# Transformer-style block with attention, memory, MLP, state-space mixing and expert retrieval

A Trainium2 kernel in Tile, and a series of changes to it. Each change is traced through the code, then its result is given.

The kernel carries 256 tokens in two 128-row tiles `xt` through an attention and convolution mixer, a memory cross-attention, an MLP, a state-space mixer over four groups `g`, and a routed expert lookup. Weights arrive as a list of 1024-column units: `load_raw` moves two of them per DMA into tag `raw`, `convert` splits each into a high and a low part, and every `unit` call takes the next one, so `_layout` has to list units in the order of use. `mm3` builds a product from three matmuls over the split parts into PSUM, where tags `mm` and `y` own four banks each. In the `g` loop the four `ys` banks accumulate over all passes and are added to `xt` after it. A tile takes a slot of its tag at its first write and returns it after its last access, and the semaphores are generated from the recorded reads and writes.

## The inputs

The reference program's inputs, by name, type and shape:

~~~text
x: float32 [1, 256, 1024]
mem: float32 [1, 256, 1024]
norm_mix_pre: float32 [1, 1024]
norm_mix_post: float32 [1, 1024]
w_in: float32 [1, 1024, 2568]
b_forget: float32 [1, 8]
conv_w: float32 [1, 31, 512]
conv_b: float32 [1, 512]
conv_ln_g: float32 [1, 512]
conv_ln_b: float32 [1, 512]
w_out: float32 [1, 1024, 1024]
norm_mem_pre: float32 [1, 1024]
norm_mem_post: float32 [1, 1024]
norm_memkv: float32 [1, 1024]
w_mq: float32 [1, 1024, 512]
w_mk: float32 [1, 1024, 512]
w_mv: float32 [1, 1024, 512]
w_mo: float32 [1, 512, 1024]
norm_mlp_pre: float32 [1, 1024]
norm_mlp_post: float32 [1, 1024]
w_up: float32 [1, 1024, 4096]
w_down: float32 [1, 4096, 1024]
meta_tokens_2: float32 [16, 1024]
g_mix_2: float32 [1, 1024]
w_in_2: float32 [1, 1024, 5656]
conv_ssd_w_2: float32 [1, 4, 2560]
conv_ssd_b_2: float32 [1, 2560]
dt_bias_2: float32 [1, 24]
a_log_2: float32 [1, 24]
d_skip_2: float32 [1, 24]
ssd_norm_w_2: float32 [1, 1536]
conv_sc_w_2: float32 [1, 3, 512]
w_out_2: float32 [1, 2048, 1024]
g_ffn_2: float32 [1, 1024]
w_q_2: float32 [1, 1024, 2048]
sub_keys_2: float32 [1, 8, 2, 128, 128]
expert_u_2: float32 [1, 16384, 1024]
expert_v_2: float32 [1, 16384, 1024]
g_final_2: float32 [1024]
~~~

## The kernel

This version passes the check below.

~~~python
from contextlib import ExitStack
import numpy as np
import concourse.bass as bass
import concourse.bacc as bacc
import concourse.tile as tile
from concourse import mybir
from concourse.bass_utils import run_bass_kernel_spmd
F32 = mybir.dt.float32
F32R = mybir.dt.float32r
BF = mybir.dt.bfloat16
I32 = mybir.dt.int32
U32 = mybir.dt.uint32
AF = mybir.ActivationFunctionType
ALU = mybir.AluOpType
AX = mybir.AxisListType
P = 128
D = 1024
KD = 8
T = 256
NT = 2
META = 16
TM = T + META
EPS = 1e-6
NEG = -1e30
UNIT = 1024
RAW_BUFS = 5
CONV_BUFS = 3
AHEAD = 2
GBUFS = 7
COL = {}
_n = 0
for _name, _w in (("conv_w", 124), ("conv_b", 4), ("ln_g", 4), ("ln_b", 4), ("ssd_w", 80),
                  ("ssd_b", 20), ("sc_w", 12), ("dt_bias", 1), ("b_forget", 1), ("w_f", 64),
                  ("w_dt", 192)):
    COL[_name] = _n
    _n += _w
NCOL = _n
GAINS = ("norm_mix_pre", "norm_mix_post", "norm_mem_pre", "norm_mem_post", "norm_memkv",
         "norm_mlp_pre", "norm_mlp_post", "g_mix_2", "g_ffn_2", "g_final_2")
def body(tc, nc, x, mem, meta, wts, sk, uv, cols, gains, ssdn, heads, out):
    ctx = ExitStack()
    with ctx:
        _body(ctx, tc, nc, x, mem, meta, wts, sk, uv, cols, gains, ssdn, heads, out)
def _body(ctx, tc, nc, x, mem, meta, wts, sk, uv, cols, gains, ssdn, heads, out):
    const = ctx.enter_context(tc.tile_pool(name="const", bufs=1))
    stream = ctx.enter_context(tc.tile_pool(name="stream", bufs=1))
    keep = ctx.enter_context(tc.tile_pool(name="keep", bufs=1))
    tmp = ctx.enter_context(tc.tile_pool(name="tmp", bufs=2))
    psum = ctx.enter_context(tc.tile_pool(name="psum", bufs=4, space=bass.MemoryType.PSUM))
    def ct(shape, dt, name):
        return const.tile(shape, dt, name=name, tag=name)
    def mm_bank(name="mm"):
        return psum.tile([P, 512], F32, name=name, tag="mm")
    def y_bank(name="y"):
        return psum.tile([P, 512], F32, name=name, tag="y")
    xt = [keep.tile([P, D], F32, name=f"x{i}", tag=f"x{i}") for i in range(NT)]
    for i in range(NT):
        nc.sync.dma_start(xt[i], x[i * P:(i + 1) * P])
    def gain(name):
        t = tmp.tile([P, D], F32, name="gain", tag="gain")
        g = GAINS.index(name)
        nc.scalar.dma_start(t, bass.AP(tensor=gains.tensor, offset=gains.offset + g * D,
                                       ap=[[0, P], [1, D]]))
        return t
    g_pre = gain("norm_mix_pre")
    colt = ct([P, NCOL], F32, "colt")
    nc.scalar.dma_start(colt, cols)
    def col(name, i=0, n=1, p=P):
        return colt[:p, COL[name] + i:COL[name] + i + n]
    rel = ct([P, P], F32, "rel")
    nc.gpsimd.iota(rel, pattern=[[1, P]], base=0, channel_multiplier=-1,
                   allow_small_or_imprecise_dtypes=True)
    ident = ct([P, P], F32, "ident")
    nc.vector.tensor_scalar(ident, rel, 0.0, None, op0=ALU.is_equal)
    identb = ct([P, P], BF, "identb")
    nc.vector.tensor_copy(identb, ident)
    triu = ct([P, P], F32, "triu")
    nc.vector.tensor_scalar(triu, rel, 0.0, None, op0=ALU.is_ge)
    trilr = ct([P, P], F32R, "trilr")
    nc.vector.tensor_scalar(trilr, rel, 0.0, None, op0=ALU.is_lt)
    tril = trilr.bitcast(F32)
    mask_q = ct([P, 2, 4, P], BF, "mask_q")
    nc.vector.memset(mask_q, 0.0)
    for b in ((0, 0), (0, 1), (0, 2), (0, 3), (1, 1), (1, 3)):
        nc.vector.tensor_scalar(mask_q[:, b[0], b[1]], rel, 0.0, NEG, op0=ALU.is_gt, op1=ALU.mult)
    mask_s = ct([P, 4, P], BF, "mask_s")
    for j in range(4):
        nc.vector.tensor_scalar(mask_s[:, j], rel, 0.0, NEG, op0=ALU.is_lt, op1=ALU.mult)
    ones = ct([P, P], F32, "ones")
    nc.vector.memset(ones, 1.0)
    inv512 = ct([P, P], F32, "inv512")
    nc.vector.memset(inv512, 1.0 / 512)
    nhalf = ct([P, 4], F32, "nhalf")
    nc.vector.memset(nhalf, -0.5)
    iota16 = ct([P, 16], F32, "iota16")
    nc.gpsimd.iota(iota16, pattern=[[1, 16]], base=0, channel_multiplier=0,
                   allow_small_or_imprecise_dtypes=True)
    def small(n, name, dt=F32, p=P, pool=None):
        t = (pool or tmp).tile([P, n], dt, name=name, tag="s_" + name, bufs=4)
        return t[:p]
    NU = wts.shape[0]
    st = {"raw": [], "ready": [], "next": 0, "conv": 0, "lo": lambda i: nc.vector}
    def load_raw():
        i = st["next"]
        if i >= NU:
            return
        t = stream.tile([P, 2 * UNIT], F32, name="raw", tag="raw", bufs=RAW_BUFS)
        nc.sync.dma_start(t, wts[i])
        st["raw"] += [t[:, :UNIT], t[:, UNIT:]]
        st["next"] += 1
    def convert():
        if not st["raw"]:
            return
        t = st["raw"].pop(0)
        hi = stream.tile([P, UNIT], F32R, name="whi", tag="whi", bufs=CONV_BUFS)
        lo = stream.tile([P, UNIT], F32R, name="wlo", tag="wlo", bufs=CONV_BUFS)
        nc.scalar.activation(hi, t, AF.Copy)
        st["lo"](st["conv"]).tensor_sub(lo, t, hi.bitcast(F32))
        st["conv"] += 1
        st["ready"].append((hi, lo))
        if st["conv"] % 2 == 0:
            load_raw()
    def unit(k):
        while len(st["ready"]) < AHEAD and st["raw"]:
            convert()
        hi, lo = st["ready"].pop(0)
        return (hi.rearrange("p (k n) -> p k n", k=k), lo.rearrange("p (k n) -> p k n", k=k))
    def split(hi, lo, src, eng=None, scale=None):
        if scale is None:
            nc.scalar.activation(hi, src, AF.Copy)
            (eng or nc.vector).tensor_sub(lo, src, hi.bitcast(F32))
        else:
            nc.scalar.activation(hi, src, AF.Copy, scale=scale)
            nc.vector.scalar_tensor_tensor(lo, src, scale, hi.bitcast(F32),
                                           op0=ALU.mult, op1=ALU.subtract)
    def mm3(ps, w, h, start, stop):
        nc.tensor.matmul(ps, w[0], h[0], start=start, stop=False)
        nc.tensor.matmul(ps, w[0], h[1], start=False, stop=False)
        nc.tensor.matmul(ps, w[1], h[0], start=False, stop=stop)
    def rstd_of(src, n, p=P):
        junk = tmp.tile([P, D], F32, name="junk", tag="junk", bufs=1)
        ss = small(1, "ss", p=p)
        nc.scalar.activation(junk[:p, :n], src, AF.Square, accum_out=ss)
        ms = small(1, "ms", p=p)
        nc.vector.tensor_scalar(ms, ss, 1.0 / n, EPS, op0=ALU.mult, op1=ALU.add)
        r = small(1, "rstd", p=p)
        nc.gpsimd.tensor_tensor(r, ms, nhalf[:p, :1], op=ALU.pow)
        return r
    def scaled(dst, src, r, g):
        nc.vector.scalar_tensor_tensor(dst, src, r, g, op0=ALU.mult, op1=ALU.mult)
    def transposed(pair, src, t0, n, chunks=KD, c0=0):
        for c in range(0, chunks, 4):
            m = min(4, chunks - c)
            ps = mm_bank("tp")
            v = ps[:, :m * n].rearrange("p (c t) -> p c t", c=m)
            for j in range(m):
                nc.tensor.transpose(v[:, j], src[:n, (c + j) * P:(c + j + 1) * P], ident[:n, :n])
            s = slice(c0 + c, c0 + c + m)
            split(pair[0][:, s, t0:t0 + n], pair[1][:, s, t0:t0 + n], v)
    def pair_tile(pool, shape, name, bufs=None):
        kw = {} if bufs is None else {"bufs": bufs}
        return (pool.tile(shape, F32R, name=name + "h", tag=name + "h", **kw),
                pool.tile(shape, F32R, name=name + "l", tag=name + "l", **kw))
    def sl(pair, *idx):
        return (pair[0][idx], pair[1][idx])
    def norm_T(pair, src, g, t0, n=P, inplace=False):
        r = rstd_of(src[:n], D, p=n)
        h = src if inplace else tmp.tile([P, D], F32, name="h", tag="h")
        scaled(h[:n], src[:n], r, g[:n])
        transposed(pair, h, t0, n)
        return h
    def feat(pair, n0, n):
        w = unit(8)
        ps = mm_bank()[:, :n]
        for k in range(KD):
            mm3(ps, sl(w, slice(None), k), sl(pair, slice(None), k, slice(n0, n0 + n)),
                k == 0, k == KD - 1)
        return ps
    def softplus(pool, src, p, n, neg=False):
        def t(nm):
            return pool.tile([P, n], F32, name=nm, tag=nm)[:p]
        sgn = -1.0 if neg else 1.0
        ab, w, w2, pp = t("sp_ab"), t("sp_w"), t("sp_w2"), t("sp_p")
        nc.vector.scalar_tensor_tensor(ab, src, -1.0, src, op0=ALU.mult, op1=ALU.max)
        nc.scalar.activation(ab, ab, AF.Exp, scale=-1.0)
        nc.vector.tensor_scalar(w, ab, 2.0, None, op0=ALU.add)
        nc.vector.reciprocal(w, w)
        nc.vector.tensor_mul(w, w, ab)
        nc.vector.tensor_mul(w2, w, w)
        nc.vector.tensor_scalar(pp, w2, 1.0 / 15, None, op0=ALU.mult)
        for m in (13, 11, 9, 7, 5, 3):
            nc.vector.scalar_tensor_tensor(pp, pp, 1.0 / m, w2, op0=ALU.add, op1=ALU.mult)
        nc.vector.scalar_tensor_tensor(pp, pp, 1.0, w, op0=ALU.add, op1=ALU.mult)
        nc.vector.tensor_scalar(ab, src, sgn, 0.0, op0=ALU.mult, op1=ALU.max)
        nc.vector.scalar_tensor_tensor(ab, pp, 2.0, ab, op0=ALU.mult, op1=ALU.add)
        return ab
    def softmax(pool, ps, nh, kl, scale=1.0):
        e = pool.tile([P, 512], F32, name="e", tag="e", bufs=2).rearrange("p (h k) -> p h k", h=nh)
        mx = small(8, "mx")[:, :nh]
        nc.vector.tensor_reduce(mx, ps, axis=AX.X, op=ALU.max)
        nm = small(8, "nm")[:, :nh]
        nc.vector.tensor_scalar(nm, mx, -scale, None, op0=ALU.mult)
        s = small(8, "sm")[:, :nh]
        for h in range(nh):
            nc.scalar.activation(e[:, h], ps[:, h], AF.Exp, bias=nm[:, h:h + 1], scale=scale,
                                 accum_out=s[:, h:h + 1])
        rs = small(8, "rs")[:, :nh]
        nc.vector.reciprocal(rs, s)
        nc.vector.tensor_mul(e, e, rs[:, :, None].to_broadcast([P, nh, kl]))
        return e
    def post(i, ys, g):
        junk = tmp.tile([P, D], F32, name="junk", tag="junk", bufs=1)
        ss = small(2, "ss2")
        for n in range(2):
            nc.scalar.activation(junk[:, :512], ys[n], AF.Square, accum_out=ss[:, n:n + 1])
        ms = small(1, "ms")
        nc.vector.tensor_add(ms, ss[:, 0:1], ss[:, 1:2])
        nc.vector.tensor_scalar(ms, ms, 1.0 / D, EPS, op0=ALU.mult, op1=ALU.add)
        r = small(1, "rstd")
        nc.gpsimd.tensor_tensor(r, ms, nhalf[:, :1], op=ALU.pow)
        t = tmp.tile([P, D], F32, name="h", tag="h")
        for n in range(2):
            s = slice(512 * n, 512 * n + 512)
            scaled(t[:, s], ys[n], r, g[:, s])
            nc.vector.tensor_add(xt[i][:, s], xt[i][:, s], t[:, s])
    def tok(ys, pair, kps, start, stop):
        for j, kp in enumerate(kps):
            w = unit(2)
            for i in range(NT):
                for k in range(2):
                    mm3(ys[i], sl(pair, slice(None), 2 * kp + k, slice(i * P, i * P + P)),
                        sl(w, slice(None), k), start and j == 0 and k == 0,
                        stop and j == len(kps) - 1 and k == 1)
    def proj_out(pair, kps):
        ys = [[y_bank(f"y{i}{n}") for n in range(2)] for i in range(NT)]
        for n in range(2):
            tok([ys[0][n], ys[1][n]], pair, kps, True, True)
        return ys
    for _ in range(RAW_BUFS):
        load_raw()
    st["lo"] = lambda i: nc.gpsimd
    pm = ExitStack()
    pM = pm.enter_context(tc.tile_pool(name="pM", bufs=1))
    pa = ExitStack()
    pA = pa.enter_context(tc.tile_pool(name="pA", bufs=1))
    hT = pair_tile(pA, [P, KD, T], "act", bufs=2)
    for i in range(NT):
        norm_T(hT, xt[i], g_pre, i * P)
    upad = pA.tile([P, 4, 30 + T], F32, name="upad", tag="upad")
    nc.gpsimd.memset(upad[:, :, :30], 0.0)
    for c in range(4):
        gp = feat(hT, 0, T)
        sg = tmp.tile([P, T], F32, name="sg", tag="sg")
        nc.scalar.activation(sg, gp, AF.Sigmoid)
        ap = feat(hT, 0, T)
        nc.vector.tensor_mul(upad[:, c, 30:], ap, sg)
    wf = pair_tile(pA, [P, KD, 8], "wf")
    split(wf[0], wf[1], col("w_f", 0, 64).rearrange("p (k n) -> p k n", k=KD))
    fp = mm_bank()[:8, :T]
    for k in range(KD):
        mm3(fp, sl(wf, slice(None), k), sl(hT, slice(None), k), k == 0, k == KD - 1)
    fx = pA.tile([8, T], F32, name="fx", tag="fx")
    nc.vector.tensor_scalar(fx, fp, col("b_forget", p=8), None, op0=ALU.add)
    sp = softplus(pA, fx, 8, T, neg=True)
    ftp = mm_bank()
    for i in range(NT):
        nc.tensor.transpose(ftp[:, 8 * i:8 * i + 8], sp[:, i * P:(i + 1) * P], ident[:8, :8])
    fT = pA.tile([P, NT, 8], F32, name="fT", tag="fT")
    nc.vector.tensor_copy(fT, ftp[:, :16].rearrange("p (i h) -> p i h", i=NT))
    cps = mm_bank()
    nc.tensor.matmul(cps[:8, :P], fT[:, 0], triu, start=True, stop=True)
    nc.tensor.matmul(cps[:8, P:T], fT[:, 0], ones, start=True, stop=False)
    nc.tensor.matmul(cps[:8, P:T], fT[:, 1], triu, start=False, stop=True)
    ncum = pA.tile([8, T], F32, name="ncum", tag="fx")
    nc.vector.tensor_copy(ncum, cps[:8, :T])
    RB = pA.tile([104, T], F32R, name="RB", tag="RB")
    nc.gpsimd.memset(RB.bitcast(F32), 0.0)
    split(RB[0:8], RB[32:40], ncum)
    for b in range(2):
        nc.vector.tensor_copy(RB[64 + 32 * b:72 + 32 * b], ones[:8, :1].to_broadcast([8, T]))
    qT = pair_tile(pA, [P, 4, T], "qT")
    kT = pair_tile(pA, [P, 4, T], "kT")
    for dst, scale in ((qT, 0.125), (kT, None)):
        for c in range(4):
            ps = feat(hT, 0, T)
            split(dst[0][:, c], dst[1][:, c], ps, scale=scale)
    vt = pair_tile(pA, [P, NT, 512], "vt")
    vp = [y_bank(f"v{i}") for i in range(NT)]
    tok(vp, hT, range(4), True, True)
    for i in range(NT):
        split(vt[0][:, i], vt[1][:, i], vp[i])
    mt = [tmp.tile([P, D], F32, name="h", tag="h") for i in range(NT)]
    for i in range(NT):
        nc.scalar.dma_start(mt[i], mem[i * P:(i + 1) * P])
    g_kv = gain("norm_memkv")
    mT = pair_tile(pA, [P, KD, T], "act", bufs=2)
    for i in range(NT):
        norm_T(mT, mt[i], g_kv, i * P, inplace=True)
    mk = pair_tile(pM, [P, 4, T], "mk")
    mv = pair_tile(pM, [P, NT, 512], "mv")
    for c in range(4):
        ps = feat(mT, 0, T)
        split(mk[0][:, c], mk[1][:, c], ps)
    vp = [y_bank(f"mv{i}") for i in range(NT)]
    tok(vp, mT, range(4), True, True)
    for i in range(NT):
        split(mv[0][:, i], mv[1][:, i], vp[i])
    catT = pair_tile(pA, [P, KD, T], "act", bufs=2)
    for i in range(NT):
        nk = i + 1
        kl = nk * P
        hg = 4 // nk
        LB = pA.tile([104, 8, P], F32R, name="LB", tag="LB")
        nc.gpsimd.memset(LB.bitcast(F32), 0.0)
        for b in range(2):
            r = slice(32 * b, 32 * b + 8)
            sel = ident[r, r, None].to_broadcast([8, 8, P])
            nc.vector.tensor_copy(LB[r], sel)
            nm = tmp.tile([P, P], F32, name="nm8", tag="nm8")[r]
            nc.vector.tensor_scalar(nm, RB[r, i * P:(i + 1) * P].bitcast(F32), -1.0, None, op0=ALU.mult)
            nc.vector.tensor_mul(LB[64 + 32 * b:72 + 32 * b], nm[:, None, :].to_broadcast([8, 8, P]), sel)
        for c0 in range(0, 4, hg):
            PT = pair_tile(pA, [P, nk, hg, 2, P], "PT")
            for par in range(2):
                bank = mm_bank("lg")
                ps = bank.rearrange("p (h k) -> p h k", h=hg)
                nc.tensor.matmul(bank, identb, mask_q[:, i], start=True, stop=False)
                for j in range(hg):
                    nc.tensor.matmul(ps[:, j], LB[:, 2 * (c0 + j) + par], RB[:, :kl],
                                     start=False, stop=False)
                b = slice(64 * par, 64 * par + 64)
                for j in range(hg):
                    mm3(ps[:, j], sl(qT, b, c0 + j, slice(i * P, i * P + P)),
                        sl(kT, b, c0 + j, slice(0, kl)), False, j == hg - 1)
                e = softmax(pA, ps, hg, kl)
                tp = mm_bank("ptp").rearrange("p (k h q) -> p k h q", k=nk, h=hg)
                for j in range(hg):
                    for k in range(nk):
                        nc.tensor.transpose(tp[:, k, j], e[:, j, k * P:(k + 1) * P], ident)
                split(PT[0][:, :, :, par], PT[1][:, :, :, par], tp)
            for d in range(0, hg, 2):
                ps = mm_bank("pv").rearrange("p (c h q) -> p c h q", c=2, h=2)
                for j in range(2):
                    c = c0 + d + j
                    for k in range(nk):
                        mm3(ps[:, j], sl(vt, slice(None), k, slice(c * P, c * P + P)),
                            sl(PT, slice(None), k, d + j), k == 0, k == nk - 1)
                for b in range(2):
                    r = slice(64 * b, 64 * b + 64)
                    cc, tt = slice(4 + c0 + d, 6 + c0 + d), slice(i * P, i * P + P)
                    split(catT[0][r, cc, tt], catT[1][r, cc, tt], ps[r, :, b])
    cv = tmp.tile([P, D], F32, name="h", tag="h").rearrange("p (c t) -> p c t", c=4)
    for c0 in range(0, 4, 2):
        for j in reversed(range(31)):
            for c in (c0, c0 + 1):
                if j == 30:
                    nc.vector.tensor_scalar(cv[:, c], upad[:, c, 30:], col("conv_w", c * 31 + 30),
                                            col("conv_b", c), op0=ALU.mult, op1=ALU.add)
                else:
                    nc.vector.scalar_tensor_tensor(cv[:, c], upad[:, c, j:j + T],
                                                   col("conv_w", c * 31 + j), cv[:, c],
                                                   op0=ALU.mult, op1=ALU.add)
    mps = mm_bank("mean")[:, :T]
    for c in range(4):
        nc.tensor.matmul(mps, inv512, cv[:, c], start=c == 0, stop=c == 3)
    for c in range(4):
        nc.vector.tensor_sub(cv[:, c], cv[:, c], mps)
    sq = tmp.tile([P, D], F32, name="junk", tag="junk", bufs=1).rearrange("p (c t) -> p c t", c=4)
    nc.scalar.activation(sq, cv, AF.Square)
    vps = mm_bank("var")
    for i in range(NT):
        for c in range(4):
            nc.tensor.matmul(vps[:, i:i + 1], sq[:, c, i * P:(i + 1) * P], inv512[:, :1],
                             start=c == 0, stop=c == 3)
    va = small(2, "va")
    nc.vector.tensor_scalar(va, vps[:, :2], EPS, None, op0=ALU.add)
    vr = small(2, "vr")
    nc.gpsimd.tensor_tensor(vr, va, nhalf[:, :2], op=ALU.pow)
    rps = mm_bank("rb")[:, :T]
    for i in range(NT):
        dg = tmp.tile([P, P], F32, name="dg", tag="dg")
        nc.vector.tensor_scalar(dg, ident, vr[:, i:i + 1], None, op0=ALU.mult)
        nc.tensor.matmul(rps[:, i * P:(i + 1) * P], ones, dg, start=True, stop=True)
    for c in range(4):
        nc.vector.tensor_mul(cv[:, c], cv[:, c], rps)
        nc.scalar.activation(cv[:, c], cv[:, c], AF.Silu, scale=col("ln_g", c), bias=col("ln_b", c))
    split(catT[0][:, :4], catT[1][:, :4], cv)
    g_post = gain("norm_mix_post")
    g_pre = gain("norm_mem_pre")
    ys = proj_out(catT, range(4))
    for i in range(NT):
        post(i, ys[i], g_post)
    pa.close()
    st["lo"] = lambda i: nc.vector
    pa = ExitStack()
    pB = pa.enter_context(tc.tile_pool(name="pB", bufs=1))
    hT = pair_tile(pB, [P, KD, T], "hT")
    for i in range(NT):
        norm_T(hT, xt[i], g_pre, i * P)
    qT = pair_tile(pB, [P, 4, T], "qT")
    for c in range(4):
        ps = feat(hT, 0, T)
        split(qT[0][:, c], qT[1][:, c], ps)
    PT = pair_tile(pB, [P, 2, 4, T], "PT")
    for i in range(NT):
        for h0 in range(0, 4, 2):
            ps = mm_bank("lg").rearrange("p (h k) -> p h k", h=2)
            for j in range(2):
                mm3(ps[:, j], sl(qT, slice(None), h0 + j, slice(i * P, i * P + P)),
                    sl(mk, slice(None), h0 + j), True, True)
            e = softmax(pB, ps, 2, T, scale=128 ** -0.5)
            tp = mm_bank("ptp").rearrange("p (k h q) -> p k h q", k=2, h=2)
            for j in range(2):
                for k in range(2):
                    nc.tensor.transpose(tp[:, k, j], e[:, j, k * P:(k + 1) * P], ident)
            for k in range(2):
                d = (slice(None), k, slice(h0, h0 + 2), slice(i * P, i * P + P))
                split(PT[0][d], PT[1][d], tp[:, k])
    moT = pair_tile(pB, [P, 4, T], "moT")
    for h in range(4):
        ps = mm_bank("pv")[:, :T]
        for k in range(2):
            mm3(ps, sl(mv, slice(None), k, slice(h * P, h * P + P)), sl(PT, slice(None), k, h),
                k == 0, k == 1)
        split(moT[0][:, h], moT[1][:, h], ps)
    g_post = gain("norm_mem_post")
    g_pre = gain("norm_mlp_pre")
    ys = proj_out(moT, range(2))
    for i in range(NT):
        post(i, ys[i], g_post)
    hT = pair_tile(pB, [P, KD, T], "hT")
    for i in range(NT):
        norm_T(hT, xt[i], g_pre, i * P)
    ys = [[y_bank(f"y{i}{n}") for n in range(2)] for i in range(NT)]
    def up(j):
        r2 = pair_tile(pB, [P, 4, T], "r2", bufs=2)
        for c in range(4):
            ps = feat(hT, 0, T)
            r = tmp.tile([P, T], F32, name="sg", tag="sg")
            nc.scalar.activation(r, ps, AF.Relu)
            r_2 = tmp.tile([P, T], F32, name="rr", tag="rr")
            nc.vector.tensor_mul(r_2, r, r)
            split(r2[0][:, c], r2[1][:, c], r_2)
        return r2
    def down(j, r2):
        for n in range(2):
            tok([ys[0][n], ys[1][n]], r2, range(2), j == 0, j == 7)
    g_post = gain("norm_mlp_post")
    g_pre = gain("g_mix_2")
    prev = up(0)
    for j in range(8):
        nxt = up(j + 1) if j < 7 else None
        down(j, prev)
        prev = nxt
    for i in range(NT):
        post(i, ys[i], g_post)
    pa.close()
    pm.close()
    st["lo"] = lambda i: nc.gpsimd if i % 2 else nc.vector
    pa = ExitStack()
    pC = pa.enter_context(tc.tile_pool(name="pC", bufs=1))
    hT = pair_tile(pC, [P, KD, TM], "hT")
    mtt = tmp.tile([P, D], F32, name="h", tag="h")
    nc.scalar.dma_start(mtt[:META], meta)
    norm_T(hT, mtt, g_pre, 0, META)
    for i in range(NT):
        norm_T(hT, xt[i], g_pre, META + i * P)
    hb = pC.tile([P, 48], F32, name="hb", tag="hb")
    nc.scalar.dma_start(hb, bass.AP(tensor=heads.tensor, offset=heads.offset, ap=[[0, P], [1, 48]]))
    wdt = pair_tile(pC, [P, KD, 24], "wdt")
    split(wdt[0], wdt[1], col("w_dt", 0, 192).rearrange("p (k n) -> p k n", k=KD))
    dps = mm_bank()[:24, :TM]
    for k in range(KD):
        mm3(dps, sl(wdt, slice(None), k), sl(hT, slice(None), k), k == 0, k == KD - 1)
    dtx = pC.tile([24, TM], F32, name="dtx", tag="dtx")
    nc.vector.tensor_scalar(dtx, dps, col("dt_bias", p=24), None, op0=ALU.add)
    dtt = pC.tile([P, 3, 24], F32, name="dtt", tag="dtt")
    nc.vector.memset(dtt, 0.0)
    tps = mm_bank("dtp")
    for i, (t0, n) in enumerate(((0, META), (META, P), (META + P, P))):
        nc.tensor.transpose(tps[:n, 24 * i:24 * i + 24], dtx[:, t0:t0 + n], ident[:24, :24])
        nc.vector.tensor_copy(dtt[:n, i], tps[:n, 24 * i:24 * i + 24])
    spd = softplus(pC, dtt.rearrange("p i h -> p (i h)"), P, 72)
    dt3 = pC.tile([P, 3, 24], F32, name="dt3", tag="dt3")
    nc.vector.tensor_copy(dt3, spd.rearrange("p (i h) -> p i h", i=3))
    ea = pC.tile([P, 24], F32, name="ea", tag="ea")
    nc.scalar.activation(ea, hb[:, :24], AF.Exp)
    a3 = pC.tile([P, 3, 24], F32, name="a3", tag="a3")
    for i in range(3):
        nc.vector.scalar_tensor_tensor(a3[:, i], dt3[:, i], -1.0, ea, op0=ALU.mult, op1=ALU.mult)
    ah = pair_tile(pC, [P, 3, 24], "ah")
    split(ah[0], ah[1], a3)
    aps = mm_bank("acs")
    for i in range(NT):
        nc.tensor.matmul(aps[:, 24 * i:24 * i + 24], triu, a3[:, 1 + i], start=True, stop=True)
    ecs = pC.tile([P, NT, 24], F32, name="ecs", tag="ecs")
    nc.scalar.activation(ecs, aps[:, :48].rearrange("p (i h) -> p i h", i=NT), AF.Exp)
    dps = mm_bank("dec")
    nc.tensor.matmul(dps[:META, :24], tril[:META, :META], a3[:META, 0], start=True, stop=True)
    nc.tensor.matmul(dps[:, 24:48], tril, a3[:, 1], start=True, stop=True)
    nc.tensor.matmul(dps[:, 48:72], ones, a3[:, 1], start=True, stop=True)
    dec = pC.tile([P, 3, 24], F32, name="dec", tag="dec")
    nc.scalar.activation(dec[:META, 0], dps[:META, :24], AF.Exp)
    nc.scalar.activation(dec[:, 1:], dps[:, 24:72].rearrange("p (i h) -> p i h", i=2), AF.Exp)
    dd = pC.tile([P, 2, 24], F32, name="dd", tag="dd")
    nc.vector.tensor_mul(dd[:META, 0], dt3[:META, 0], dec[:META, 0])
    nc.vector.tensor_mul(dd[:, 1], dt3[:, 1], dec[:, 1])
    def conv_silu(ps, ch, name="xsT"):
        acc = pC.tile([P, TM], F32, name="acc", tag="acc", bufs=2)
        nc.scalar.activation(acc, ps, AF.Identity, scale=col("ssd_w", 4 * ch + 3), bias=col("ssd_b", ch))
        for s in range(1, 4):
            nc.vector.scalar_tensor_tensor(acc[:, s:], ps[:, :TM - s], col("ssd_w", 4 * ch + 3 - s),
                                           acc[:, s:], op0=ALU.mult, op1=ALU.add)
        o = pC.tile([P, TM], F32, name=name, tag=name, bufs=4)
        nc.scalar.activation(o, acc, AF.Silu)
        return o
    GW = 384
    def hbc(ap, p=P):
        return ap[:, :, None].to_broadcast([p, 6, 64])
    def h6(ap):
        return ap.rearrange("p (h d) -> p h d", h=6)
    def gt_(name, w=GW, bufs=1):
        return pC.tile([P, w], F32, name=name, tag=name, bufs=bufs)
    def short_conv(c, cat):
        cp = feat(hT, 0, TM)
        cs = pC.tile([P, TM], F32, name="acc", tag="acc", bufs=2)
        nc.scalar.activation(cs, cp, AF.Copy)
        xp = feat(hT, 0, TM)
        pr = pC.tile([P, TM], F32, name="xsT", tag="xsT", bufs=4)
        nc.vector.tensor_mul(pr, xp, cs)
        a = tmp.tile([P, T], F32, name="rr", tag="rr")
        nc.vector.tensor_scalar(a, pr[:, META:], col("sc_w", 3 * c + 2), None, op0=ALU.mult)
        for s in range(1, 3):
            nc.vector.scalar_tensor_tensor(a, pr[:, META - s:TM - s], col("sc_w", 3 * c + 2 - s), a,
                                           op0=ALU.mult, op1=ALU.add)
        bp = feat(hT, META, T)
        y = tmp.tile([P, T], F32, name="sg", tag="sg")
        nc.vector.tensor_mul(y, bp, a)
        split(cat[0][:, 3], cat[1][:, 3], y)
    ys = [[y_bank(f"y{i}{n}") for n in range(2)] for i in range(NT)]
    for g in range(4):
        hs = slice(6 * g, 6 * g + 6)
        cat = pair_tile(pC, [P, 4, T], "cat", bufs=2)
        BT = pair_tile(pC, [P, TM], "BT")
        CT = pair_tile(pC, [P, T], "CT")
        Bt = pair_tile(pC, [P, 2, P], "Bt")
        b = conv_silu(feat(hT, 0, TM), 12 + g)
        split(BT[0], BT[1], b)
        ps = mm_bank("btp")
        nc.tensor.transpose(ps[:META, :P], b[:, :META], ident)
        nc.tensor.transpose(ps[:, P:T], b[:, META:META + P], ident)
        split(Bt[0][:META, 0], Bt[1][:META, 0], ps[:META, :P])
        split(Bt[0][:, 1], Bt[1][:, 1], ps[:, P:T])
        c = conv_silu(feat(hT, 0, TM), 16 + g)
        split(CT[0], CT[1], c[:, META:])
        E = pC.tile([P, 12, P], F32, name="E", tag="E")
        for q in range(3):
            ps = mm_bank("dcy")
            rr = []
            for part in range(2):
                r = pC.tile([P, 4, P], F32R, name="R", tag=f"R{part}", bufs=2)
                av = ah[part].bitcast(F32)
                for j in range(2):
                    i, h = divmod(4 * q + 2 * j, 6)
                    nc.gpsimd.tensor_mul(
                        r[:, 2 * j:2 * j + 2], triu[:, None, :].to_broadcast([P, 2, P]),
                        av[:, 1 + i, 6 * g + h:6 * g + h + 2][:, :, None].to_broadcast([P, 2, P]))
                rr.append(r)
            nc.tensor.matmul(ps, identb, mask_s, start=True, stop=False)
            nc.tensor.matmul(ps, trilr, rr[0], start=False, stop=False)
            nc.tensor.matmul(ps, trilr, rr[1], start=False, stop=True)
            nc.scalar.activation(E[:, 4 * q:4 * q + 4], ps.rearrange("p (c l) -> p c l", c=4), AF.Exp)
        xs = [conv_silu(feat(hT, 0, TM), 3 * g + c) for c in range(3)]
        xdec = pair_tile(pC, [P, 2, GW], "xdec")
        xdt = pair_tile(pC, [P, NT, GW], "xdt")
        ps = mm_bank("xm")
        for c in range(3):
            nc.tensor.transpose(ps[:META, c * P:(c + 1) * P], xs[c][:, :META], ident)
        t = gt_("xd", bufs=2)
        nc.vector.tensor_mul(h6(t[:META]), h6(ps[:META, :GW]), hbc(dd[:META, 0, hs], META))
        split(xdec[0][:META, 0], xdec[1][:META, 0], t[:META])
        Y = []
        for i in range(NT):
            ps = mm_bank("xt")
            for c in range(3):
                t0 = META + i * P
                nc.tensor.transpose(ps[:, c * P:(c + 1) * P], xs[c][:, t0:t0 + P], ident)
            t = gt_("xd", bufs=2)
            nc.vector.tensor_mul(h6(t), h6(ps[:, :GW]), hbc(dt3[:, 1 + i, hs]))
            split(xdt[0][:, i], xdt[1][:, i], t)
            if i == 0:
                t2 = gt_("z")
                nc.gpsimd.tensor_mul(h6(t2), h6(t), hbc(dec[:, 1, hs]))
                split(xdec[0][:, 1], xdec[1][:, 1], t2, eng=nc.gpsimd)
            y = gt_(f"Y{i}")
            nc.vector.tensor_mul(h6(y), h6(ps[:, :GW]), hbc(hb[:, 24 + 6 * g:30 + 6 * g]))
            Y.append(y)
        s0 = mm_bank("s0")[:, :GW]
        mm3(s0, sl(Bt, slice(0, META), 0), sl(xdec, slice(0, META), 0), True, True)
        s1 = mm_bank("s1")[:, :GW]
        mm3(s1, sl(Bt, slice(None), 1), sl(xdec, slice(None), 1), True, True)
        pv = pair_tile(pC, [P, NT, GW], "pv")
        split(pv[0][:, 0], pv[1][:, 0], s0)
        t = gt_("xd", bufs=2)
        nc.vector.tensor_mul(h6(t), h6(s0), hbc(dec[:, 2, hs]))
        nc.vector.tensor_add(t, s1, t)
        split(pv[0][:, 1], pv[1][:, 1], t)
        for i in range(NT):
            tt = slice(i * P, i * P + P)
            cb = mm_bank("cb")[:, :P]
            mm3(cb, sl(BT, slice(None), slice(META + i * P, META + i * P + P)),
                sl(CT, slice(None), tt), True, True)
            M = E[:, 6 * i:6 * i + 6]
            nc.vector.tensor_mul(M, M, cb[:, None, :].to_broadcast([P, 6, P]))
            Mp = pair_tile(pC, [P, 6, P], "Mp")
            split(Mp[0], Mp[1], M, eng=nc.gpsimd)
            yo = mm_bank("yo")[:, :GW]
            mm3(yo, sl(CT, slice(None), tt), sl(pv, slice(None), i), True, True)
            yd = mm_bank("yd")[:, :GW]
            for h in range(6):
                mm3(yd[:, 64 * h:64 * h + 64], sl(Mp, slice(None), h),
                    sl(xdt, slice(None), i, slice(64 * h, 64 * h + 64)), True, True)
            t = gt_("xd", bufs=2)
            nc.vector.tensor_mul(h6(t), h6(yo), hbc(ecs[:, i, hs]))
            nc.vector.tensor_add(t, yd, t)
            nc.gpsimd.tensor_add(Y[i], Y[i], t)
        short_conv(g, cat)
        sn = gt_("sn")
        nc.scalar.dma_start(sn, bass.AP(tensor=ssdn.tensor, offset=ssdn.offset + g * GW,
                                        ap=[[0, P], [1, GW]]))
        zp = [mm_bank(f"z{i}")[:, :GW] for i in range(NT)]
        for kp in range(4):
            w = unit(1)
            w = tuple(a[:, 0, :2 * GW].rearrange("p (k n) -> p k n", k=2) for a in w)
            for i in range(NT):
                t0 = META + i * P
                for k in range(2):
                    mm3(zp[i], sl(hT, slice(None), 2 * kp + k, slice(t0, t0 + P)),
                        sl(w, slice(None), k), kp == 0 and k == 0, kp == 3 and k == 1)
        for i in range(NT):
            z = gt_("z")
            nc.scalar.activation(z, zp[i], AF.Silu)
            nc.vector.tensor_mul(z, z, Y[i])
            r = rstd_of(z, GW)
            scaled(z, z, r, sn)
            transposed(cat, z, i * P, P, chunks=3)
        for kp in range(2):
            for n in range(2):
                tok([ys[0][n], ys[1][n]], cat, [kp], g == 0 and kp == 0, g == 3 and kp == 1)
    g_ffn = gain("g_ffn_2")
    for i in range(NT):
        for n in range(2):
            s = slice(512 * n, 512 * n + 512)
            nc.vector.tensor_add(xt[i][:, s], ys[i][n], xt[i][:, s])
    pa.close()
    st["lo"] = lambda i: nc.vector
    pa = ExitStack()
    pD = pa.enter_context(tc.tile_pool(name="pD", bufs=1))
    pq = ExitStack()
    pQ = pq.enter_context(tc.tile_pool(name="pQ", bufs=1))
    n2T = pair_tile(pQ, [P, KD, T], "n2T")
    n2 = []
    for i in range(NT):
        r = rstd_of(xt[i], D)
        h = pD.tile([P, D], F32, name=f"n2{i}", tag=f"n2{i}")
        scaled(h, xt[i], r, g_ffn)
        transposed(n2T, h, i * P, P)
        n2.append(h)
    g_fin = gain("g_final_2")
    skp = pair_tile(pQ, [P, 16, P], "skp")
    t = stream.tile([P, 2 * UNIT], F32, name="raw", tag="raw", bufs=RAW_BUFS)
    nc.sync.dma_start(t, sk)
    split(skp[0], skp[1], t.rearrange("p (c k) -> p c k", c=16))
    S = []
    for h in range(8):
        sp_ = mm_bank("sc").rearrange("p (i s k) -> p i s k", i=NT, s=2)
        for half in range(2):
            ps = feat(n2T, 0, T)
            qp = pair_tile(pQ, [P, T], "qp", bufs=2)
            split(qp[0], qp[1], ps)
            for i in range(NT):
                mm3(sp_[:, i, half], sl(qp, slice(None), slice(i * P, i * P + P)),
                    sl(skp, slice(None), 2 * h + half), True, True)
        s_sb = pD.tile([P, NT, 2, P], F32, name=f"S{h}", tag=f"S{h}")
        nc.scalar.activation(s_sb, sp_, AF.Copy)
        S.append(s_sb)
    def top16(v, ix, src, wk):
        nc.vector.max(v[:, 0:8], src)
        nc.vector.max_index(ix[:, 0:8], v[:, 0:8], src)
        nc.vector.match_replace(wk, v[:, 0:8], src, -3.0e38)
        nc.vector.max(v[:, 8:16], wk)
        nc.vector.max_index(ix[:, 8:16], v[:, 8:16], wk)
    def route(i, h):
        v = small(32, "v", pool=pD).rearrange("p (s k) -> p s k", s=2)
        ix = small(32, "ix", U32, pool=pD).rearrange("p (s k) -> p s k", s=2)
        for half in range(2):
            wk = pD.tile([P, P], F32, name="wk", tag="wk")
            top16(v[:, half], ix[:, half], S[h][:, i, half], wk)
        cand = pD.tile([P, 256], F32, name="cand", tag="cand")
        nc.vector.tensor_tensor(cand.rearrange("p (a b) -> p a b", a=16),
                                v[:, 0, :, None].to_broadcast([P, 16, 16]),
                                v[:, 1, None, :].to_broadcast([P, 16, 16]), op=ALU.add)
        best = small(16, "best", pool=pD)
        pos = small(16, "pos", U32, pool=pD)
        wk2 = pD.tile([P, 256], F32, name="wk2", tag="wk2")
        top16(best, pos, cand, wk2)
        ab = small(32, "ab", U32, pool=pD).rearrange("p (s k) -> p s k", s=2)
        nc.vector.tensor_scalar(ab[:, 0], pos, 4, None, op0=ALU.logical_shift_right)
        nc.vector.tensor_scalar(ab[:, 1], pos, 15, None, op0=ALU.bitwise_and)
        abf = small(32, "abf", pool=pD).rearrange("p (s k) -> p s k", s=2)
        nc.vector.tensor_copy(abf, ab)
        ixf = small(32, "ixf", pool=pD).rearrange("p (s k) -> p s k", s=2)
        nc.vector.tensor_copy(ixf, ix)
        hot = pD.tile([P, 2, 16, 16], F32, name="hot", tag="hot")
        sel_ = small(32, "sel", pool=pD).rearrange("p (s k) -> p s k", s=2)
        for s in range(2):
            nc.vector.tensor_tensor(hot[:, s], abf[:, s, :, None].to_broadcast([P, 16, 16]),
                                    iota16[:, None, :].to_broadcast([P, 16, 16]), op=ALU.is_equal)
            nc.vector.tensor_mul(hot[:, s], hot[:, s], ixf[:, s, None, :].to_broadcast([P, 16, 16]))
        nc.vector.tensor_reduce(sel_, hot, axis=AX.X, op=ALU.add)
        ef = small(16, "ef", pool=pD)
        nc.vector.scalar_tensor_tensor(ef, sel_[:, 0], 128.0, sel_[:, 1], op0=ALU.mult, op1=ALU.add)
        ei = small(16, "ei", I32, pool=pD)
        nc.vector.tensor_copy(ei, ef)
        nb = small(1, "nb", pool=pD)
        nc.vector.tensor_scalar(nb, best[:, 0:1], -1.0, None, op0=ALU.mult)
        ge = small(16, "ge", pool=pD)
        gsum = small(1, "gsum", pool=pD)
        nc.scalar.activation(ge, best, AF.Exp, bias=nb, accum_out=gsum)
        gr = small(1, "gr", pool=pD)
        nc.vector.reciprocal(gr, gsum)
        gt = small(16, "gt", pool=pD)
        nc.vector.tensor_scalar(gt, ge, gr, None, op0=ALU.mult)
        return ei, gt
    pq.close()
    pE = pa.enter_context(tc.tile_pool(name="pE", bufs=1))
    NG = 4
    nrow = [-1]
    for i in range(NT):
        acc = [y_bank(f"pe{i}{n}") for n in range(2)]
        nxt = route(i, 0)
        for h in range(8):
            ei, gt = nxt
            rows = []
            for q in range(16 // NG):
                dots = small(NG, "dots")
                rows = []
                for j in range(NG):
                    e = q * NG + j
                    nrow[0] += 1
                    if nrow[0] % (RAW_BUFS + GBUFS) >= RAW_BUFS:
                        R = pE.tile([P, 2 * D], F32, name="rows", tag="rows", bufs=GBUFS)
                    else:
                        R = stream.tile([P, 2 * UNIT], F32, name="raw", tag="raw", bufs=RAW_BUFS)
                    nc.gpsimd.indirect_dma_start(
                        out=R, out_offset=None, in_=uv,
                        in_offset=bass.IndirectOffsetOnAxis(ap=ei[:, e:e + 1], axis=0))
                    jk = pD.tile([P, D], F32, name="jk", tag="jk", bufs=1)
                    nc.vector.scalar_tensor_tensor(jk, R[:, :D], 1.0, n2[i], op0=ALU.mult,
                                                   op1=ALU.mult, accum_out=dots[:, j:j + 1])
                    rows.append(R)
                act = small(NG, "act")
                nc.scalar.activation(act, dots, AF.Gelu)
                nc.vector.tensor_mul(act, act, gt[:, q * NG:q * NG + NG])
                for j in range(NG):
                    e = q * NG + j
                    dg = pD.tile([P, P], F32, name="dgl", tag="dgl", bufs=4)
                    nc.scalar.activation(dg, ident, AF.Copy, scale=act[:, j:j + 1])
                    for n in range(2):
                        nc.tensor.matmul(acc[n], dg, rows[j][:, D + 512 * n:D + 512 * n + 512],
                                         start=h == 0 and e == 0, stop=h == 7 and e == 15)
                if q == 1 and h < 7:
                    nxt = route(i, h + 1)
        o = tmp.tile([P, D], F32, name="h", tag="h")
        for n in range(2):
            s = slice(512 * n, 512 * n + 512)
            nc.vector.tensor_add(o[:, s], acc[n], xt[i][:, s])
        r = rstd_of(o, D)
        scaled(o, o, r, g_fin)
        nc.sync.dma_start(out[i * P:(i + 1) * P], o)
    pa.close()
def _feat(w, n0, n1):
    k = w.shape[0] // P
    return [w[:, c:c + P].reshape(k, P, P).transpose(1, 0, 2).reshape(P, UNIT) for c in range(n0, n1, P)]
def _tok(w, kp, n0, n=512):
    u = w[kp * 256:kp * 256 + 256, n0:n0 + n].reshape(2, P, n).transpose(1, 0, 2).reshape(P, 2 * n)
    if u.shape[1] < UNIT:
        u = np.concatenate([u, np.zeros((P, UNIT - u.shape[1]), u.dtype)], axis=1)
    return u
def _layout(a):
    f = np.float32
    w_in, w_out = a["w_in"][0], a["w_out"][0]
    u = []
    for c in range(4):
        u += _feat(w_in, 512 + c * P, 512 + (c + 1) * P) + _feat(w_in, c * P, (c + 1) * P)
    u += _feat(w_in, 1024, 2048)
    u += [_tok(w_in, kp, 2048) for kp in range(4)]
    u += _feat(a["w_mk"][0], 0, 512)
    u += [_tok(a["w_mv"][0], kp, 0) for kp in range(4)]
    u += [_tok(w_out, kp, n) for n in (0, 512) for kp in range(4)]
    u += _feat(a["w_mq"][0], 0, 512)
    u += [_tok(a["w_mo"][0], kp, n) for n in (0, 512) for kp in range(2)]
    up, down = a["w_up"][0], a["w_down"][0]
    ups = [_feat(up, 512 * j, 512 * j + 512) for j in range(8)]
    downs = [[_tok(down, 2 * j + kp, n) for n in (0, 512) for kp in range(2)] for j in range(8)]
    u += ups[0]
    for j in range(8):
        if j < 7:
            u += ups[j + 1]
        u += downs[j]
    w2 = a["w_in_2"][0]
    for g in range(4):
        u += _feat(w2, 3072 + P * g, 3200 + P * g) + _feat(w2, 3584 + P * g, 3712 + P * g)
        u += _feat(w2, 1536 + 384 * g, 1536 + 384 * (g + 1))
        for o in (4632, 5144, 4120):
            u += _feat(w2, o + g * P, o + (g + 1) * P)
        u += [_tok(w2, kp, 384 * g, 384) for kp in range(4)]
        wo2 = a["w_out_2"][0]
        wo2 = np.concatenate([wo2[384 * g:384 * g + 384], wo2[1536 + P * g:1664 + P * g]], axis=0)
        u += [_tok(wo2, kp, n) for kp in range(2) for n in (0, 512)]
    sk = a["sub_keys_2"][0].reshape(16, P, P).transpose(2, 0, 1)
    u += _feat(a["w_q_2"][0], 0, 2048)
    wts = np.stack([np.concatenate(u[i:i + 2], axis=1) for i in range(0, len(u), 2)])
    def chunks(v):
        return v.reshape(-1, P).T
    def head(v):
        c = np.zeros((P, 1), f)
        c[:v.shape[0], 0] = v
        return c
    def taps(w):
        return w.reshape(w.shape[0], -1, P).transpose(2, 1, 0).reshape(P, -1)
    def thin(w):
        return w.reshape(KD, P, -1).transpose(1, 0, 2).reshape(P, -1)
    cols = np.concatenate([
        taps(a["conv_w"][0]), chunks(a["conv_b"][0]), chunks(a["conv_ln_g"][0]),
        chunks(a["conv_ln_b"][0]), taps(a["conv_ssd_w_2"][0]), chunks(a["conv_ssd_b_2"][0]),
        taps(a["conv_sc_w_2"][0]), head(a["dt_bias_2"][0]), head(a["b_forget"][0]),
        thin(w_in[:, 2560:2568]), thin(w2[:, 4096:4120])], axis=1)
    gains = np.stack([np.ravel(a[n]) for n in GAINS])
    return {
        "x": a["x"][0], "mem": a["mem"][0], "meta": a["meta_tokens_2"], "wts": wts, "sk": sk.reshape(P, 2 * UNIT),
        "uv": np.concatenate([a["expert_u_2"][0], a["expert_v_2"][0]], axis=1),
        "cols": cols, "gains": gains, "ssdn": np.ravel(a["ssd_norm_w_2"]),
        "heads": np.concatenate([np.ravel(a["a_log_2"]), np.ravel(a["d_skip_2"])]),
    }
def kernel(**inputs):
    arrays = {k: np.ascontiguousarray(v) for k, v in
              _layout({k: np.asarray(v) for k, v in inputs.items()}).items()}
    nc = bacc.Bacc("TRN2", target_bir_lowering=False, num_devices=1)
    args = [nc.dram_tensor("in_" + n, v.shape, mybir.dt.from_np(v.dtype), kind="ExternalInput").ap()
            for n, v in arrays.items()]
    o = nc.dram_tensor("out_0_dram", (T, D), F32, kind="ExternalOutput").ap()
    with tile.TileContext(nc) as tc:
        body(tc, nc, *args, o)
    r = run_bass_kernel_spmd(nc, [{"in_" + n: v for n, v in arrays.items()}], core_ids=[0])
    return r.results[0]["out_0_dram"].reshape(1, T, D)
~~~

## The check

Each version is built for the chip and then run in the instruction-level simulator with its race detector on. The run must end, and the outputs must be finite and agree with the reference within bounds. A version can fail by a data race (a PSUM bank conflict among them), a semaphore race, a deadlock, NaN or inf, wrong values, a read of memory that it has not written, or a refusal by the build. The simulator fills memory that was never written with NaN and refuses most reads of bytes that still belong to an earlier tile. Tile gives a tile its slot at its first write; tiles of one tag take their slots in the order in which the code first writes them, while other ready work may be reordered; a deadlock over slots is found when the kernel is built.

## Change 1, to the kernel above

~~~diff
--- before.py
+++ after.py
@@ -555,7 +555,7 @@
         split(CT[0], CT[1], c[:, META:])
         E = pC.tile([P, 12, P], F32, name="E", tag="E")
         for q in range(3):
-            ps = mm_bank("dcy")
+            ps = y_bank("dcy")
             rr = []
             for part in range(2):
                 r = pC.tile([P, 4, P], F32R, name="R", tag=f"R{part}", bufs=2)
@@ -573,7 +573,7 @@
         xs = [conv_silu(feat(hT, 0, TM), 3 * g + c) for c in range(3)]
         xdec = pair_tile(pC, [P, 2, GW], "xdec")
         xdt = pair_tile(pC, [P, NT, GW], "xdt")
-        ps = mm_bank("xm")
+        ps = y_bank("xm")
         for c in range(3):
             nc.tensor.transpose(ps[:META, c * P:(c + 1) * P], xs[c][:, :META], ident)
         t = gt_("xd", bufs=2)
~~~

The change allocates the `dcy` and `xm` PSUM tiles in the `g` loop with `y_bank` instead of `mm_bank`. Two things are to be checked: whether tag `y` has a slot free for `dcy` and `xm` in every pass of the `g` loop given the lifetime of the four `ys` tiles, and whether each `dcy` bank is read into `E` before its slot passes to a later tile.

Pool `psum` has `bufs=4`, so tag `y` owns four banks. In pass `g == 0` the three `dcy` tiles and `xm` are written and read before any `ys` tile is written. The pass ends with `tok([ys[0][n], ys[1][n]], cat, [kp], g == 0 and kp == 0, g == 3 and kp == 1)`, which first writes all four `ys`. Their reader is `nc.vector.tensor_add(xt[i][:, s], ys[i][n], xt[i][:, s])` after the loop, so four slots are held and none is free.

In pass 1, `nc.tensor.matmul(ps, identb, mask_s, start=True, stop=False)` needs a fifth slot for `dcy` at `q` = 0. The `ys` slots return only after the `tok` calls of passes 1 to 3. Pass 1's `tok` reads `cat`, which needs `z`, `Y`, `yd`, `Mp`, `M` and `E` in turn, and `E[:, 4 * q:4 * q + 4]` is the `Exp` of that same `dcy`. The circle is closed.

A `dcy` that has a bank is read by that one activation, and its slot returns only afterwards, so the second place holds.

Verdict: it deadlocks.

Result: the version deadlocked.

~~~text
DeadlockException: Deadlock detected!
Tile R_4860 (needed by I-4861, InstTensorTensor from kernel.py::565) is waiting for a slot of tag 'R0' of pool 'pC' (bufs=2); all of that tag's slots are held by R_4838, R_4849.
Tile R_4863 (needed by I-4864, InstTensorTensor from kernel.py::565) is waiting for a slot of tag 'R1' of pool 'pC' (bufs=2); all of that tag's slots are held by R_4841, R_4852.
Tile sn_5847 (needed by I-5848, InstDMACopy from kernel.py::629) is waiting for a slot of tag 'sn' (without tag= or offset=, a tile's tag is its name) of pool 'pC' (bufs=1); all of that tag's slots are held by sn_5208.
Tile dcy_4837 (needed by I-4844, InstMatmult from kernel.py::569) is waiting for a slot of tag 'y' of pool 'psum' (bufs=4); all of that tag's slots are held by y00_4100, y01_4101, y10_4102, y11_4103.
[cut]
~~~

## Change 2, to the kernel above

~~~diff
--- before.py
+++ after.py
@@ -614,9 +614,9 @@
             nc.vector.tensor_mul(M, M, cb[:, None, :].to_broadcast([P, 6, P]))
             Mp = pair_tile(pC, [P, 6, P], "Mp")
             split(Mp[0], Mp[1], M, eng=nc.gpsimd)
-            yo = mm_bank("yo")[:, :GW]
+            yo = y_bank("yo")[:, :GW]
             mm3(yo, sl(CT, slice(None), tt), sl(pv, slice(None), i), True, True)
-            yd = mm_bank("yd")[:, :GW]
+            yd = y_bank("yd")[:, :GW]
             for h in range(6):
                 mm3(yd[:, 64 * h:64 * h + 64], sl(Mp, slice(None), h),
                     sl(xdt, slice(None), i, slice(64 * h, 64 * h + 64)), True, True)
~~~

The change allocates the `yo` and `yd` PSUM tiles with `y_bank` instead of `mm_bank`. Two things are to be checked: whether the six `mm3` groups written into `yd` keep each other's finished columns intact, and whether tag `y` can give `yo` and `yd` slots in every pass of the `g` loop alongside the four `ys` accumulators.

Each `mm3` into `yd[:, 64 * h:64 * h + 64]` issues three matmuls, with `start` true on the first alone, and the six groups follow one another over disjoint 64-column ranges of one bank. The Trainium skill's page "PSUM — Partial Sum Buffer" states that such a first matmul clears written bits over the bank, not data. Group `h` has all three products when group `h + 1` starts, so finished columns survive.

Tag `y` owns four banks. In pass 0, `yo` and `yd` for both `i` are written and read ahead of `ys`. The `tok` calls closing that pass first write the four `ys` tiles, which are held until the `nc.vector.tensor_add` into `xt` after the loop: four held, none free.

In pass 1 the first matmul of `mm3(yo, ...)` at `i` = 0 needs a fifth slot. A `ys` slot returns only after pass 1's `tok`, which reads `cat`, made from `z` and `Y[0]`. `nc.gpsimd.tensor_add(Y[i], Y[i], t)` needs `t`, which is computed from that `yo`. Each waits for the other, and the build stops.

Verdict: it deadlocks.

Result: the version deadlocked.

~~~text
DeadlockException: Deadlock detected!
Tile sn_5847 (needed by I-5848, InstDMACopy from kernel.py::629) is waiting for a slot of tag 'sn' (without tag= or offset=, a tile's tag is its name) of pool 'pC' (bufs=1); all of that tag's slots are held by sn_5208.
Tile R_5499 (needed by I-5500, InstTensorTensor from kernel.py::565) is waiting for a slot of tag 'R0' of pool 'pC' (bufs=2); all of that tag's slots are held by R_5477, R_5488.
Tile R_5502 (needed by I-5503, InstTensorTensor from kernel.py::565) is waiting for a slot of tag 'R1' of pool 'pC' (bufs=2); all of that tag's slots are held by R_5480, R_5491.
Tile yo_5044 (needed by I-5045, InstMatmult from kernel.py::137) is waiting for a slot of tag 'y' of pool 'psum' (bufs=4); all of that tag's slots are held by y00_4100, y01_4101, y10_4102, y11_4103.
[cut]
~~~

## Change 3, to the kernel above

~~~diff
--- before.py
+++ after.py
@@ -23,10 +23,10 @@
 EPS = 1e-6
 NEG = -1e30
 UNIT = 1024
-RAW_BUFS = 5
+RAW_BUFS = 3
 CONV_BUFS = 3
 AHEAD = 2
-GBUFS = 7
+GBUFS = 9
 COL = {}
 _n = 0
 for _name, _w in (("conv_w", 124), ("conv_b", 4), ("ln_g", 4), ("ln_b", 4), ("ssd_w", 80),
@@ -289,22 +289,6 @@
     tok(vp, hT, range(4), True, True)
     for i in range(NT):
         split(vt[0][:, i], vt[1][:, i], vp[i])
-    mt = [tmp.tile([P, D], F32, name="h", tag="h") for i in range(NT)]
-    for i in range(NT):
-        nc.scalar.dma_start(mt[i], mem[i * P:(i + 1) * P])
-    g_kv = gain("norm_memkv")
-    mT = pair_tile(pA, [P, KD, T], "act", bufs=2)
-    for i in range(NT):
-        norm_T(mT, mt[i], g_kv, i * P, inplace=True)
-    mk = pair_tile(pM, [P, 4, T], "mk")
-    mv = pair_tile(pM, [P, NT, 512], "mv")
-    for c in range(4):
-        ps = feat(mT, 0, T)
-        split(mk[0][:, c], mk[1][:, c], ps)
-    vp = [y_bank(f"mv{i}") for i in range(NT)]
-    tok(vp, mT, range(4), True, True)
-    for i in range(NT):
-        split(mv[0][:, i], mv[1][:, i], vp[i])
     catT = pair_tile(pA, [P, KD, T], "act", bufs=2)
     for i in range(NT):
         nk = i + 1
@@ -349,7 +333,7 @@
                     r = slice(64 * b, 64 * b + 64)
                     cc, tt = slice(4 + c0 + d, 6 + c0 + d), slice(i * P, i * P + P)
                     split(catT[0][r, cc, tt], catT[1][r, cc, tt], ps[r, :, b])
-    cv = tmp.tile([P, D], F32, name="h", tag="h").rearrange("p (c t) -> p c t", c=4)
+    cv = pA.tile([P, 4, T], F32, name="cv", tag="cv")
     for c0 in range(0, 4, 2):
         for j in reversed(range(31)):
             for c in (c0, c0 + 1):
@@ -385,6 +369,22 @@
         nc.vector.tensor_mul(cv[:, c], cv[:, c], rps)
         nc.scalar.activation(cv[:, c], cv[:, c], AF.Silu, scale=col("ln_g", c), bias=col("ln_b", c))
     split(catT[0][:, :4], catT[1][:, :4], cv)
+    mt = [tmp.tile([P, D], F32, name="h", tag="h") for i in range(NT)]
+    for i in range(NT):
+        nc.scalar.dma_start(mt[i], mem[i * P:(i + 1) * P])
+    g_kv = gain("norm_memkv")
+    mT = pair_tile(pA, [P, KD, T], "act", bufs=2)
+    for i in range(NT):
+        norm_T(mT, mt[i], g_kv, i * P, inplace=True)
+    mk = pair_tile(pM, [P, 4, T], "mk")
+    mv = pair_tile(pM, [P, NT, 512], "mv")
+    for c in range(4):
+        ps = feat(mT, 0, T)
+        split(mk[0][:, c], mk[1][:, c], ps)
+    vp = [y_bank(f"mv{i}") for i in range(NT)]
+    tok(vp, mT, range(4), True, True)
+    for i in range(NT):
+        split(mv[0][:, i], mv[1][:, i], vp[i])
     g_post = gain("norm_mix_post")
     g_pre = gain("norm_mem_pre")
     ys = proj_out(catT, range(4))
@@ -537,10 +537,11 @@
         y = tmp.tile([P, T], F32, name="sg", tag="sg")
         nc.vector.tensor_mul(y, bp, a)
         split(cat[0][:, 3], cat[1][:, 3], y)
-    ys = [[y_bank(f"y{i}{n}") for n in range(2)] for i in range(NT)]
+    cats = []
     for g in range(4):
         hs = slice(6 * g, 6 * g + 6)
-        cat = pair_tile(pC, [P, 4, T], "cat", bufs=2)
+        cat = pair_tile(pC, [P, 4, T], "cat", bufs=4)
+        cats.append(cat)
         BT = pair_tile(pC, [P, TM], "BT")
         CT = pair_tile(pC, [P, T], "CT")
         Bt = pair_tile(pC, [P, 2, P], "Bt")
@@ -555,7 +556,7 @@
         split(CT[0], CT[1], c[:, META:])
         E = pC.tile([P, 12, P], F32, name="E", tag="E")
         for q in range(3):
-            ps = mm_bank("dcy")
+            ps = y_bank("dcy")
             rr = []
             for part in range(2):
                 r = pC.tile([P, 4, P], F32R, name="R", tag=f"R{part}", bufs=2)
@@ -573,7 +574,7 @@
         xs = [conv_silu(feat(hT, 0, TM), 3 * g + c) for c in range(3)]
         xdec = pair_tile(pC, [P, 2, GW], "xdec")
         xdt = pair_tile(pC, [P, NT, GW], "xdt")
-        ps = mm_bank("xm")
+        ps = y_bank("xm")
         for c in range(3):
             nc.tensor.transpose(ps[:META, c * P:(c + 1) * P], xs[c][:, :META], ident)
         t = gt_("xd", bufs=2)
@@ -581,7 +582,7 @@
         split(xdec[0][:META, 0], xdec[1][:META, 0], t[:META])
         Y = []
         for i in range(NT):
-            ps = mm_bank("xt")
+            ps = y_bank("xt")
             for c in range(3):
                 t0 = META + i * P
                 nc.tensor.transpose(ps[:, c * P:(c + 1) * P], xs[c][:, t0:t0 + P], ident)
@@ -595,9 +596,9 @@
             y = gt_(f"Y{i}")
             nc.vector.tensor_mul(h6(y), h6(ps[:, :GW]), hbc(hb[:, 24 + 6 * g:30 + 6 * g]))
             Y.append(y)
-        s0 = mm_bank("s0")[:, :GW]
+        s0 = y_bank("s0")[:, :GW]
         mm3(s0, sl(Bt, slice(0, META), 0), sl(xdec, slice(0, META), 0), True, True)
-        s1 = mm_bank("s1")[:, :GW]
+        s1 = y_bank("s1")[:, :GW]
         mm3(s1, sl(Bt, slice(None), 1), sl(xdec, slice(None), 1), True, True)
         pv = pair_tile(pC, [P, NT, GW], "pv")
         split(pv[0][:, 0], pv[1][:, 0], s0)
@@ -607,7 +608,7 @@
         split(pv[0][:, 1], pv[1][:, 1], t)
         for i in range(NT):
             tt = slice(i * P, i * P + P)
-            cb = mm_bank("cb")[:, :P]
+            cb = y_bank("cb")[:, :P]
             mm3(cb, sl(BT, slice(None), slice(META + i * P, META + i * P + P)),
                 sl(CT, slice(None), tt), True, True)
             M = E[:, 6 * i:6 * i + 6]
@@ -644,9 +645,11 @@
             r = rstd_of(z, GW)
             scaled(z, z, r, sn)
             transposed(cat, z, i * P, P, chunks=3)
+    ys = [[y_bank(f"y{i}{n}") for n in range(2)] for i in range(NT)]
+    for g in range(4):
         for kp in range(2):
             for n in range(2):
-                tok([ys[0][n], ys[1][n]], cat, [kp], g == 0 and kp == 0, g == 3 and kp == 1)
+                tok([ys[0][n], ys[1][n]], cats[g], [kp], g == 0 and kp == 0, g == 3 and kp == 1)
     g_ffn = gain("g_ffn_2")
     for i in range(NT):
         for n in range(2):
@@ -815,6 +818,7 @@
         for o in (4632, 5144, 4120):
             u += _feat(w2, o + g * P, o + (g + 1) * P)
         u += [_tok(w2, kp, 384 * g, 384) for kp in range(4)]
+    for g in range(4):
         wo2 = a["w_out_2"][0]
         wo2 = np.concatenate([wo2[384 * g:384 * g + 384], wo2[1536 + P * g:1664 + P * g]], axis=0)
         u += [_tok(wo2, kp, n) for kp in range(2) for n in (0, 512)]
~~~

The change resizes `RAW_BUFS` and `GBUFS`, moves the `mem` projections after the convolution, gives `cv` its own tile, moves several PSUM tiles to tag `y`, and defers the `w_out_2` products behind four `cat` buffers. Two things are to be checked: whether `_layout` emits units in the order `unit` consumes them, and whether every `y` tile in the `g` loop can release its slot before `ys` is first written.

After `tok(vp, hT, range(4), True, True)` the attention and the convolution call no `unit`. The moved block therefore still takes the next eight units, four `w_mk` and four `w_mv`, and `proj_out(catT, range(4))` the eight after them. A `g` pass now takes 12: B, C, three for `xs`, three in `short_conv`, four for `zp`. The deferred loop takes four per `g`, by `kp` then `n`. `_layout`, with its second `for g in range(4):`, lists 48 units and then 16 in that order, so each call gets its own block.

A pass first writes ten `y` tiles: three `dcy`, `xm`, two `xt`, `s0`, `s1` and two `cb`. They are read within the pass, into `E`, `t`, `y`, `pv` and `M`, and no such read needs a later `y` tile. In code order at most `s0` and `s1` are live together, two of four slots.

`ys` is first written by `tok` on `cats[g]`, after all 40 tiles have had their last read, and `cat` with `bufs=4` keeps all four pairs. Two more `cat` pairs cost 16 KiB in `pC`, `cv` costs 4 KiB in `pA`, and two more `rows` tiles cost 16 KiB in `pE`. No two of these pools are open together, and the two dropped `raw` tiles free 16 KiB.

Verdict: it passes the check.

Result: the version passed the check.

## Change 4, on top of change 3

~~~diff
--- before.py
+++ after.py
@@ -615,9 +615,9 @@
             nc.vector.tensor_mul(M, M, cb[:, None, :].to_broadcast([P, 6, P]))
             Mp = pair_tile(pC, [P, 6, P], "Mp")
             split(Mp[0], Mp[1], M, eng=nc.gpsimd)
-            yo = mm_bank("yo")[:, :GW]
+            yo = y_bank("yo")[:, :GW]
             mm3(yo, sl(CT, slice(None), tt), sl(pv, slice(None), i), True, True)
-            yd = mm_bank("yd")[:, :GW]
+            yd = y_bank("yd")[:, :GW]
             for h in range(6):
                 mm3(yd[:, 64 * h:64 * h + 64], sl(Mp, slice(None), h),
                     sl(xdt, slice(None), i, slice(64 * h, 64 * h + 64)), True, True)
~~~

The change allocates `yo` and `yd` with `y_bank` instead of `mm_bank`, in the version that writes `ys` after the `g` loop. Two things are to be checked: whether the four `y` slots can serve `s0`, `s1`, `cb`, `yo` and `yd` in first-write order without a circular wait, and whether `yo` and `yd` are fully read into `t` before their slots are reused.

A pass first writes fourteen `y` tiles in this order: three `dcy`, `xm`, two `xt`, `s0`, `s1`, then `cb`, `yo`, `yd` for each `i`. `s0` and `s1` are last read by the `split` into `pv`, the multiply into `t` and `nc.vector.tensor_add(t, s1, t)`, all before `cb`. `cb` is read by the multiply into `M` before `yo` is written.

At the first write of `yd` only `yo` is still unread, so code order uses at most two of the four slots. The reader of `yo` needs `ecs` and an `xd` slot, not `yd`. `ys` is written after the loop, when all 56 tiles have been read, so no wait points at a later `y` tile.

`nc.vector.tensor_mul(h6(t), h6(yo), hbc(ecs[:, i, hs]))` reads all 384 columns of `yo`. `nc.vector.tensor_add(t, yd, t)` reads all 384 of `yd`, after the 18 matmuls of its six groups. These are the only readers, and a slot returns after every access of its tile, so the next writer of either bank waits for them.

Verdict: it passes the check.

Result: the version passed the check.

## Change 5, on top of change 4

~~~diff
--- before.py
+++ after.py
@@ -23,10 +23,10 @@
 EPS = 1e-6
 NEG = -1e30
 UNIT = 1024
-RAW_BUFS = 3
+RAW_BUFS = 5
 CONV_BUFS = 3
 AHEAD = 2
-GBUFS = 9
+GBUFS = 7
 COL = {}
 _n = 0
 for _name, _w in (("conv_w", 124), ("conv_b", 4), ("ln_g", 4), ("ln_b", 4), ("ssd_w", 80),
~~~

The change sets `RAW_BUFS` from 3 to 5 and `GBUFS` from 9 to 7. Two things are to be checked: whether the `nrow` rotation over tags `raw` and `rows` still matches the slots each tag owns, and whether the larger `stream` pool fits in SBUF together with every pool open beside it, including `pC` with its four `cat` pairs.

The test `nrow[0] % (RAW_BUFS + GBUFS) >= RAW_BUFS` has period 12 and now sends five rows to `raw` and seven to `rows`. The two `tile` calls take `bufs=RAW_BUFS` and `bufs=GBUFS` from the same constants, so the rotation matches the slots.

Per partition, `stream` holds five `raw` tiles of 8192 bytes and three each of `whi` and `wlo` at 4096, which is 65536. `const` takes 8544, `keep` 8192, `tmp` 28160 and `pM` 16384. The Trainium skill's page "SBUF — State Buffer" gives 224 KiB less 16 KiB of descriptor scratch, about 208 KiB, so about 86000 remain for `pA`.

`pA` needs 32768 for two `act` pairs, 32768 for `qT`, `kT`, `vt` and `PT`, 16384 for `LB`, `e`, `cv` and the softplus tiles, 4576 for `upad` and 2624 for the small ones: 89120, which is about 3100 too many. `pC`, at 117280 against about 102400 once `pM` is closed, does not fit either, but `pA` is opened earlier and is met first. The build has no place for `pA`.

Verdict: the build refuses it.

Result: the version was refused by the build.

~~~text
ValueError: Not enough space for pool "pA" with 87.03125 kb per partition, max_allocated=0 in MemoryType.SB. There was 84 kb per partition left
  Pool allocated at kernel.py:245
  line 858, in kernel: body(tc, nc, *args, o)
  line 42, in body: with ctx:
~~~

## Change 6, to the kernel above

~~~diff
--- before.py
+++ after.py
@@ -537,10 +537,11 @@
         y = tmp.tile([P, T], F32, name="sg", tag="sg")
         nc.vector.tensor_mul(y, bp, a)
         split(cat[0][:, 3], cat[1][:, 3], y)
-    ys = [[y_bank(f"y{i}{n}") for n in range(2)] for i in range(NT)]
+    cats = []
     for g in range(4):
         hs = slice(6 * g, 6 * g + 6)
-        cat = pair_tile(pC, [P, 4, T], "cat", bufs=2)
+        cat = pair_tile(pC, [P, 4, T], "cat", bufs=4)
+        cats.append(cat)
         BT = pair_tile(pC, [P, TM], "BT")
         CT = pair_tile(pC, [P, T], "CT")
         Bt = pair_tile(pC, [P, 2, P], "Bt")
~~~

The change drops the `ys` allocation before the `g` loop, raises `cat` to four buffers and collects the pairs in a list `cats`. Two things are to be checked: whether the `ys` that the loop's `tok` calls now reach names banks that can be accumulated afresh and read at the end, and whether `pC` with four `cat` pairs fits in SBUF beside the other open pools.

With the allocation gone, `ys` still names the four tiles bound before `def up(j)`. `post(i, ys[i], g_post)` has read them by then, and the first `tok` into each bank passes `g == 0 and kp == 0` as `start`, so its first matmul overwrites instead of adding. The `g` loop writes no other `y` tile, and the closing `nc.vector.tensor_add` reads these same banks. The four banks serve.

`pair_tile(pC, [P, 4, T], "cat", bufs=4)` makes eight tiles of 4096 bytes per partition, 32768. The other tiles of `pC` are `hT` at 17408, `xdec`, `xdt`, `pv` and `Mp` at 24576, `R` at 8192, `E` at 6144, `BT`, `CT` and `Bt` at 6272, `acc` and `xsT` at 6528, the `gt_` tiles at 9216 and 6176 of head-sized tiles: 117280 in all.

Open beside it are `const` 8544, `stream` 65536, `keep` 8192 and `tmp` 28160. The Trainium skill's SBUF page leaves about 208 KiB after the descriptor scratch, so about 102400 remain. `pC` is about 14900 bytes too large and cannot be placed.

Verdict: the build refuses it.

Result: the version was refused by the build.

~~~text
ValueError: Not enough space for pool "pC" with 114.53125 kb per partition, max_allocated=0 in MemoryType.SB. There was 100 kb per partition left
  Pool allocated at kernel.py:461
  line 855, in kernel: body(tc, nc, *args, o)
  line 42, in body: with ctx:
~~~
